# A change to a kernel

A Trainium2 kernel in raw Bass. Each change is traced through the code before it is run; then its result is given, and at the end why.

## The inputs

From the reference program:

~~~python
D_MODEL = 2048
BATCH = 1
SEQ = 256
DEPTH = 2
GRID_W = 64
CTX_LEN = 256
N_MIXERS = 2
N_ATTN = (DEPTH + N_MIXERS - 1) // N_MIXERS
N_CONV = DEPTH // N_MIXERS
DIFF_HEADS = 8
HEAD_DIM = 128
V_HEAD_DIM = 2 * HEAD_DIM
QK_WIDTH = DIFF_HEADS * 2 * HEAD_DIM
V_WIDTH = DIFF_HEADS * V_HEAD_DIM
QKV_WIDTH = 2 * QK_WIDTH + V_WIDTH
ROPE_THETA = 10000.0
Q_BLOCK = 128
CONV_W = 3
D_FF = 5632
N_MOD = 6
EPS = 1e-6
kernel_name = "hybrid_diffattn_shortconv_dit_trunk"
_drawn_inputs = setup_inputs
def setup_inputs(seed: int = 0) -> dict:
    key = jax.random.key(seed)
    ks = jax.random.split(key, 24)
    f32 = jnp.float32
    nrm = lambda k, shape, s: jax.random.normal(k, shape, f32) * s
    d = D_MODEL
    return {
        "x": nrm(ks[0], (BATCH, SEQ, d), 1.0),
        "c": nrm(ks[1], (BATCH, d), 1.0),
        "ctx": nrm(ks[2], (BATCH, CTX_LEN, d), 1.0),
        "c_ctx": nrm(ks[3], (d,), 1.0),
        "w_ada": nrm(ks[4], (DEPTH, d, N_MOD * d), 0.5 * d ** -0.5),
        "b_ada": nrm(ks[5], (DEPTH, N_MOD * d), 0.02),
        "attn_w_qkv": nrm(ks[6], (N_ATTN, d, QKV_WIDTH), d ** -0.5),
        "attn_w_o": nrm(ks[7], (N_ATTN, V_WIDTH, d), V_WIDTH ** -0.5),
        "attn_lambda_q1": nrm(ks[8], (N_ATTN, HEAD_DIM), 0.1),
        "attn_lambda_k1": nrm(ks[9], (N_ATTN, HEAD_DIM), 0.1),
        "attn_lambda_q2": nrm(ks[10], (N_ATTN, HEAD_DIM), 0.1),
        "attn_lambda_k2": nrm(ks[11], (N_ATTN, HEAD_DIM), 0.1),
        "attn_subln_gain": 1.0 + nrm(ks[12], (N_ATTN, V_HEAD_DIM), 0.02),
        "sconv_w_in": nrm(ks[13], (N_CONV, d, 3 * d), d ** -0.5),
        "sconv_conv": nrm(ks[14], (N_CONV, CONV_W, d), CONV_W ** -0.5),
        "sconv_w_out": nrm(ks[15], (N_CONV, d, d), d ** -0.5),
        "ffn_w_up": nrm(ks[16], (DEPTH, d, 2 * D_FF), d ** -0.5),
        "ffn_conv": nrm(ks[17], (DEPTH, CONV_W, 2 * D_FF), CONV_W ** -0.5),
        "ffn_w_down": nrm(ks[18], (DEPTH, D_FF, d), D_FF ** -0.5),
        "final_gain": 1.0 + nrm(ks[19], (d,), 0.02),
    }
def setup_inputs(seed=0):
    import zlib
    import numpy as np
    out = dict(_drawn_inputs(seed))
    spreads = {}
    factors = {'attn_lambda_q1': 5.025,
     'attn_lambda_k1': 6.644,
     'attn_lambda_q2': 5.146,
     'attn_lambda_k2': 4.212,
     'attn_subln_gain': 8.0,
     'final_gain': 2.919}
    for name, (base, spread) in spreads.items():
        noise = np.random.default_rng([zlib.crc32(name.encode()), seed]).standard_normal(out[name].shape)
        drawn = base * np.exp(spread * noise) if base else spread * noise
        out[name] = __import__('jax').numpy.asarray(drawn.astype(out[name].dtype))
    for name, factor in factors.items():
        out[name] = (out[name] * factor).astype(out[name].dtype)
    return out
~~~

## The kernel

This version passes the check below. Parts that the changes do not touch are left out, as marked.

~~~python
import concourse.bass as bass
from concourse import mybir
from contextlib import ExitStack
import math
F32 = mybir.dt.float32
F32R = mybir.dt.float32r
ACT = mybir.ActivationFunctionType
ALU = mybir.AluOpType
AX_X = mybir.AxisListType.X
P = 128
D = 2048
T = 256
# ... lines 13 to 26 left out
ADA_COLS = 512
ADA_SLABS = 6 * D // ADA_COLS
ADA_FIRST = 2 * D // ADA_COLS
ADA_SLOTS, ADA_SLOTS_KV = 2, 4
SHIFTS = 2
PHASES = {"k": (8, 4), "q": (8, 4), "o": (8, 4), "up0": (44, 4), "dn0": (8, 12),
          "sin": (24, 4), "so": (8, 4), "up1": (44, 4), "dn1": (8, 12)}
V_UNITS = 32
UNITS, SLABS = {}, {}
_u, _s = V_UNITS, 0
# ... lines 37 to 47 left out
ADA_WIDE = (2, 12)
# ... lines 49 to 64 left out
def ada_vec(j):
    if isinstance(j, int) and j >= 16:
        return B1 + (SH1_1, G1, SH2_1)[(j - 16) // 4] + 4 * (j % 4)
    return 4 * j + 4 * ADA_FIRST
O_FIRST = ((0, 0), (0, 1), (1, 0), (1, 1), (0, 2), (1, 2), (0, 3), (1, 3))
def task_bank(n):
# ... lines 71 to 76 stand in the diff
            w_out, w_up, conv_ffn, w_down, final_gain, ident_in, rope_cos_in, rope_sin_in, out):
    tiles = lambda w: w.rearrange("(t p) n -> p t n", p=P)
    qkv_w, o_w, in_w, out_w = tiles(w_qkv[0]), tiles(w_o[0]), tiles(w_in[0]), tiles(w_out[0])
    up_w, dn_w = [tiles(w_up[l]) for l in range(2)], [tiles(w_down[l]) for l in range(2)]
    ada_w = [tiles(w_ada[l]) for l in range(2)]
# ... lines 82 to 84 left out
    with ExitStack() as scope:
        KB = 1024
# ... lines 87 to 93 left out
        at_x = at_ada + 10 * KB
        at_small = at_x + 32 * KB + 2 * KT * SHIFTS * 4
        small = [at_small]
        def at(name, shape, dt, offset):
            return nc.alloc_sbuf_tensor_at(name, shape, dt, offset=offset)
# ... lines 99 to 106 left out
        xs = at("xs", [P, KT, 2 * T], F32R, at_x)
        xm = at("xm", [P, KT, 2 * T], F32, at_x)
        xs_sin = at("xs_sin", [P, KT, 2 * T], F32R, at_u + 32 * KB)
        xm_sin = at("xm_sin", [P, KT, 2 * T], F32, at_u + 32 * KB)
        plain_u = [at(name, [P, KT, 2, T + SHIFTS], F32R, offset)
                   for name, offset in (("u_up0", at_u), ("u_sin", at_x), ("u_up1", at_u + 32 * KB))]
# ... lines 113 to 116 left out
        ada_ring = at("ada_ring", [P, 2, 2, ADA_COLS], F32, at_ada)
        ada_sum = at("ada_sum", [P, ADA_COLS], F32, at_ada + 8 * KB)
        ada_sum_b = at("ada_sum_b", [P, ADA_COLS], F32, at_res + 6 * KB)
        ada_ring_kv = at("ada_ring_kv", [P, 2, 2, ADA_COLS], F32, at_res + 8 * KB)
        ada_slot = lambda n: ada_ring[:, n, :, :] if n < ADA_SLOTS else ada_ring_kv[:, n - ADA_SLOTS, :, :]
        x_tok = at("x_tok", [P, 2, D], F32, at_u)
        ctx_tok = at("ctx_tok", [P, 2, D], F32, at_u + 16 * KB)
# ... lines 124 to 130 stand in the diff
        vec_rows = at("vec_rows", [P, 8, P], F32, at_hi + 12 * KB)
        broad_ring = at("broad_ring", [P, 2, D], F32, at_u + 64 * KB)
        broad_sum = at("broad_sum", [P, D], F32, at_u + 80 * KB)
        mod_rows = at("mod_rows", [2, ADA_COLS], F32, at_ada + 4 * KB)
        start_sum = at("start_sum", [P, 2, ADA_COLS], F32, at_ada)
# ... lines 136 to 147 left out
        x_again = at("x_again", [P, 2, D], F32, at_x)
# ... lines 149 to 158 left out
        second_sum = {"up0": broad_sum[:, 0:ADA_COLS].rearrange("p (a n) -> p a n", a=2), "dn0": part_a[:, :, :],
                      "sin": at("sin_sum", [P, 2, T], F32, at_x)[:, :, :]}
        out_tok = at("out_tok", [P, 2, D], F32, at_x)
        ident = little("ident", [P, P])
        ones = little("ones", [P, P])
# ... lines 164 to 191 left out
        ps = scope.enter_context(nc.psum_tensor("ps", [P, 8, 512], F32))
        sem = lambda name: scope.enter_context(nc.semaphore(name))
# ... lines 194 to 210 left out
        mod_copied, mod_turned, mod_made, h_made, h_hi = (
            sem("mod_copied"), sem("mod_turned"), sem("mod_made"), sem("h_made"), sem("h_hi"))
# ... lines 213 to 215 left out
        ada_step, ada_reduced, ada_added = sem("ada_step"), sem("ada_reduced"), sem("ada_added")
# ... lines 217 to 222 left out
        xs_ready = sem("xs_ready")
# ... lines 224 to 240 left out
        def wait(eng, s, n):
            if isinstance(n, int) and n <= 0:
                return
            eng.wait_ge(s, n)
        def first(i, h):
            return isinstance(i, int) and i == 0 and h == 0
# ... lines 247 to 266 left out
        def in_up(phase, i, n):
            broad = 16 * i + n - 16 if isinstance(i, int) else -1
# ... lines 269 to 271 left out
        def _(sp):
            def ada_rows(q, col):
                return ada_w[0][:, 2 * q:2 * q + 2, col:col + ADA_COLS]
            def to_multiply(n):
                g, q = n // 8 + 1, n % 8
                wait(sp, start_used, n - 3)
                sp.dma_start(start_ring[:, n % 4, :, :], ada_rows(q, SH1 * P + g * ADA_COLS)).then_inc(start_full[n % 4], 16)
            def to_sum(n):
                g, q = n // 8 + 1, n % 8
                sp.wait_ge(start_step, 32 if n < 4 else 32 + 4 * (n - 3))
                sp.dma_start(sums_slot(n), ada_rows(q, SC1 * P + g * ADA_COLS)).then_inc(sums_full[n % 4], 16)
            def load(quad, slot, w, tile, n_tiles, col):
                wait(sp, lo_made, 4 * quad + slot - 3)
# ... lines 285 to 287 left out
            def v_unit(n):
                g, slab, k = n // 8, n % 8 // 2, n % 2
                wait(sp, lo_made, n - 3)
# ... lines 291 to 305 left out
            for n in range(28, V_UNITS):
# ... lines 307 to 344 left out
        def _(pool):
            nc.gpsimd.memset(ones[:, :], 1.0).then_inc(ones_made, 1)
# ... lines 347 to 355 left out
                loads += [(r[0:88, 2 + n, :], rows(conv_ffn[0, n])), (r[88:104, 2 + n, :], rows(conv_in[0, n])),
                          (r[0:88, 5 + n, :], rows(conv_ffn[1, n]))]
            for dst, src in loads:
                pool.dma_start(dst, src).then_inc(vecs_loaded, 16)
            assert len(loads) == 21
# ... lines 361 to 369 stand in the diff
                                   ).then_inc(ada_full[q % slots], 16)
            pool.wait_ge(first_used, 8)
            for j in range(ADA_WIDE[0]):
                for q in range(8):
                    wait(pool, ada_step, 16 * j + 2 * q - 2)
                    pool.dma_start(early_ring[:, q % 2, :, :],
                                   ada_w[0][:, 2 * q:2 * q + 2, (ADA_FIRST + j) * ADA_COLS:(ADA_FIRST + j + 1) * ADA_COLS]
                                   ).then_inc(early_full[q % 2], 16)
            wide_slab = lambda j: ada_slab(j, 0, j * ADA_COLS + ADA_FIRST * ADA_COLS, ADA_SLOTS_KV)
            wide_slab(ADA_WIDE[0])
            with pool.Fori(ADA_WIDE[0] + 1, ADA_WIDE[1]) as j:
# ... lines 381 to 383 left out
            def chunk(j, q):
                layer = 0 if j < 16 else 1
                col = (ADA_FIRST + j) * ADA_COLS if j < 16 else (0, G1 * P, SH2 * P)[(j - 16) // 4] + j % 4 * ADA_COLS
                wait(pool, ada_step, 16 * j + (2 * q + 2 - 2 * ADA_SLOTS))
                pool.dma_start(ada_slot(q % ADA_SLOTS), ada_w[layer][:, 2 * q:2 * q + 2, col:col + ADA_COLS]
                               ).then_inc(ada_full[q % ADA_SLOTS], 16)
            def broad_part(b, t):
                wait(pool, broad_step, 16 * b + t - 1)
# ... lines 392 to 415 left out
        def _(se):
# ... lines 417 to 423 left out
            def square_rows(n, loaded, tok):
                se.wait_ge(loaded, 16)
                for t in range(2):
                    wait(se, rows_squared, 2 * n + t)
# ... lines 428 to 436 left out
            def copy_rows(g):
# ... lines 438 to 441 left out
                wait(se, mod_turned, g)
                nc.scalar.activation(mod_rows[:, :], ps[0:2, 6, :], ACT.Copy).then_inc(mod_copied, 1)
            def modulate(g, m):
                se.wait_ge(mod_made, 2 * g + 2)
# ... lines 446 to 452 left out
            def hi(quad, slot, n_tiles=KU):
                se.wait_ge(raw_full[slot], 16 * quad + 16)
                wait(se, w_used, 4 * quad + slot - 3)
# ... lines 456 to 467 left out
            def keep_v(n):
                slab = n // 2
                se.wait_ge(w_used, n + 1)
                bank = task_bank(n)
                nc.scalar.activation(v_rows[:, 2 * (n % 2):2 * (n % 2) + 2, slab * VSLAB:(slab + 1) * VSLAB], ps[:, bank:bank + 2, :], ACT.Copy
                                     ).then_inc(v_kept, 1)
            for g in range(4):
                for u in range(8):
                    n = 8 * g + u
                    if n + 2 < V_UNITS:
# ... lines 478 to 482 left out
                        keep_v(n - 2)
                    if u == 6 and g < 3:
                        copy_rows(g + 1)
                    if n == 3:
# ... lines 487 to 494 stand in the diff
                if phase == "o" and isinstance(s, int) and s == 0:
                    se.wait_ge(w_used, UNITS["o"] + O_FIRST.index((0, 3)) + 1)
                else:
                    se.wait_ge(w_used, per_slab * s + (UNITS[phase] + per_slab))
                nc.scalar.activation(dst, ps[:, bank:bank + 2, 0:T], ACT.Copy).then_inc(a_copied, 1)
# ... lines 500 to 504 left out
            def k_point(k, s, h):
                if k == 2:
                    se.wait_ge(w_used, 4 * s + (UNITS["k"] + 4))
                    nc.scalar.activation(k_t[:, bass.ds(2 * s, 2), T:2 * T], ps[:, 2:4, 0:T], ACT.Copy).then_inc(ctx_copied, 1)
                    wait(se, rope_done, s)
# ... lines 510 to 516 left out
            def res_point(k, phase, s, h, n_res, per_slab=4):
                if k == 2:
                    wait(se, res_made, s + n_res)
                    copy_a(phase, s, 2 * h, y[:, :, :], per_slab)
                if k == 3:
                    se.wait_ge(res_made, s + (n_res + 1))
                    wait(se, sq_added, s + n_res)
# ... lines 524 to 532 left out
            def gained(s):
                wait(se, fin_turned, s)
# ... lines 535 to 561 left out
            def up_copy(phase, j, which, h):
                wait(se, taps_done, 2 * j + (TAPS[phase] + which))
# ... lines 564 to 576 left out
            def g_point(k, phase, j, h):
                if k == 2 and not (isinstance(j, int) and j == 0):
                    up_copy(phase, j, 0, h)
                if k == 3:
                    wait(se, act_made, j + PAIRS[phase])
                    up_mid(phase, j, 0, part_a)
            def v_up_point(k, phase, j, h):
                if k == 0:
                    up_silu(phase, j)
                if k == 2 and not (isinstance(j, int) and j == 0):
# ... lines 587 to 596 left out
            def exponentials(h, t):
                n = 2 * h + t
                se.wait_ge(neg_made, n + 1)
                wait(se, at_made, n)
# ... lines 601 to 603 left out
            def keep_a(h, t):
                n = 2 * h + t
                se.wait_ge(at_made, n + 1)
                wait(se, o_made, n - 1)
                nc.scalar.activation(a_t[:, t, :], ps[:, 6, :], ACT.Copy).then_inc(at_copied, 1)
            def square_o(h, parity):
                for t in range(2):
                    n = 2 * h + t
                    se.wait_ge(o_copied, n + 1)
                    wait(se, o_squared, n)
# ... lines 614 to 618 left out
            def gain(h):
                se.wait_ge(o_turned, h + 1)
                se.wait_ge(xs_ready, h + 8)
# ... lines 622 to 626 left out
            def attention_point(k, h, parity):
                at = lambda m: not isinstance(h, int) or 0 <= h + m < HEADS
# ... lines 629 to 643 left out
            def q_pair(i):
                for h in range(2):
                    for k in range(4):
# ... lines 647 to 649 left out
                        elif k == 2:
# ... lines 651 to 653 left out
            def keep_x(*parts):
                if parts[0] == 0:
                    se.wait_ge(ada_step, 16 * ADA_WIDE[1])
# ... lines 657 to 680 left out
            se.wait_ge(ada_added, 12)
# ... lines 682 to 727 left out
            def sin_point(k, j, h, which):
                if which == 0:
                    if k == 2 and not (isinstance(j, int) and j == 0):
                        wait(se, gx_made, j)
                        copy_a("sin", 3 * j, 2 * h, part_a[:, :, :])
                elif which == 1:
                    if k == 2 and not (isinstance(j, int) and j == 0):
                        wait(se, taps_done, j + TAPS["sin"])
                        copy_a("sin", 3 * j + 1, 2 * h, y[:, :, :])
                    if k == 3:
                        se.wait_ge(gx_made, j + 1)
                        wait(se, z_mul, j)
# ... lines 740 to 743 left out
                else:
                    if k == 2:
                        wait(se, z_made, j)
# ... lines 747 to 750 left out
            def sin_six(i):
                for n in range(6):
                    for k in range(4):
                        hi(6 * i + (UNITS["sin"] // 4 + n), k)
                        if first(i, n):
                            if k == 0:
                                se.wait_ge(ada_added, 20)
                                shift_hi(1)
                            res_point(k, "dn0", 7, 1, RES["dn0"], 12)
                        elif n % 3 == 0:
# ... lines 761 to 763 left out
                        if isinstance(i, int) and i == 0:
# ... lines 765 to 779 left out
            se.wait_ge(ada_added, ADA_LAST)
# ... lines 781 to 792 left out
        def _(ve):
# ... lines 794 to 800 left out
            for scale in (B0 + SC1, B0 + SC2):
                v = vec[:, scale:scale + 16]
                last = nc.vector.tensor_scalar(v, v, 1.0, None, ALU.add)
# ... lines 804 to 806 left out
            def norm_rows(n):
                of = slice(2 * n, 2 * n + 2)
                ve.wait_ge(rows_squared, 2 * n + 2)
                nc.vector.tensor_scalar(row_var[:, of], row_sum[:, of], 1.0 / D, EPS, ALU.mult, ALU.add).then_inc(rows_var, 1)
# ... lines 811 to 817 left out
            def turn_kept():
# ... lines 819 to 828 left out
                for scale in (B1 + SC1_1, B1 + SC2_1):
                    v = vec[:, scale:scale + 16]
                    nc.vector.tensor_scalar(v, v, 1.0, None, ALU.add)
# ... lines 832 to 837 left out
            def add_mod(col, products):
                for m, table in enumerate((vec, ctx_mod)):
                    v = table[:, col:col + 4]
                    last = nc.vector.tensor_tensor(v, v, products[:, m, :], ALU.add)
                last.then_inc(mod_made, 1)
            def low_h(g, m):
                xn, dst = ((xn_l, xs), (xn_c, cs))[m]
                ve.wait_ge(h_hi, 2 * g + (m + 1))
                nc.vector.tensor_tensor(dst[:, 4 * g:4 * g + 4, T:2 * T], xn[:, 4 * g:4 * g + 4, :],
                                        dst[:, 4 * g:4 * g + 4, 0:T], ALU.subtract).then_inc(xs_ready, 1)
            def start_chunk(g, q):
# ... lines 849 to 855 left out
                for t in (2 * q, 2 * q + 1):
                    for m in range(2):
                        w, scalar = rows[:, t % 2, :], cond[:, m, t:t + 1]
                        if t == 0:
                            wait(ve, start_reduced, g)
                            nc.vector.tensor_scalar(start_sum[:, m, :], w, scalar, None, ALU.mult).then_inc(start_step, 1)
                        else:
                            ve.wait_ge(start_step, 32 * g + 2 * t + m - 1)
                            nc.vector.scalar_tensor_tensor(out=start_sum[:, m, :], in0=w, scalar=scalar, in1=start_sum[:, m, :],
                                                           op0=ALU.mult, op1=ALU.add).then_inc(start_step, 1)
# ... lines 866 to 869 left out
            def add_mods(g):
                ve.wait_ge(start_reduced, g + 1)
                ve.wait_ge(mod_turned, g + 1)
# ... lines 873 to 889 left out
            def add_v(n):
                slab = n % 8 // 2
                ve.wait_ge(w_used, n + 1)
                bank = task_bank(n)
                v = v_rows[:, 2 * (n % 2):2 * (n % 2) + 2, slab * VSLAB:(slab + 1) * VSLAB]
                wait(ve, v_added, n - 15)
                nc.vector.tensor_tensor(v, v, ps[:, bank:bank + 2, :], ALU.add).then_inc(v_added, 1)
            def ada_chunk(j, q, sums=ada_sum, buffers=1, sum_buffers=None):
                if isinstance(j, int) and j < ADA_WIDE[0]:
                    ve.wait_ge(early_full[q % 2], 64 * j + 16 * (q // 2 + 1))
                    rows = early_ring[:, q % 2, :, :]
                elif buffers == 2:
                    slot = q % ADA_SLOTS_KV
                    ve.wait_ge(ada_full[slot], 32 * j + 16 * (q // ADA_SLOTS_KV + 1 - 2 * ADA_WIDE[0]))
                    rows = ada_slot(slot)
                else:
                    slot = q % ADA_SLOTS
                    ve.wait_ge(ada_full[slot], 64 * j + 16 * (q // ADA_SLOTS + 1 - 2 * ADA_WIDE[0] - 2 * ADA_WIDE[1]))
                    rows = ada_slot(slot)
                out = sums if len(sums.shape) == 3 else sums[:, :].rearrange("p (a n) -> p a n", a=2)
                for b in range(2):
                    t = 2 * q + b
                    w, scalar = rows[:, b, :].rearrange("p (a n) -> p a n", a=2), cond[:, 0, t:t + 1]
                    if t == 0:
                        wait(ve, ada_reduced, j + 1 - (sum_buffers or buffers))
                        nc.vector.tensor_scalar(out, w, scalar, None, ALU.mult).then_inc(ada_step, 1)
                    else:
                        ve.wait_ge(ada_step, 16 * j + t)
                        nc.vector.scalar_tensor_tensor(out=out, in0=w, scalar=scalar, in1=out,
                                                       op0=ALU.mult, op1=ALU.add).then_inc(ada_step, 1)
            def ada_add(j, bank=6, folded=None):
# ... lines 921 to 927 stand in the diff
                nc.vector.tensor_tensor(v, v, red[:, 0, :], ALU.add).then_inc(ada_added, 1)
            for g in range(4):
                for u in range(8):
                    n = 8 * g + u
                    if n + 2 < V_UNITS:
                        lo((n + 2) // 4, (n + 2) % 4)
                    if n >= 10:
                        add_v(n - 2)
                    if n == 4:
                        make_lam()
                    if g < 3:
                        for q in sums_at(u):
# ... lines 940 to 957 stand in the diff
            def ada_in_pair(phase, i, h, k):
                j = 2 * i + ADA_K
                sums = (ada_sum, ada_sum_b)[h]
                ada_chunk(j + h, 2 * k, sums, 2)
                ada_chunk(j + h, 2 * k + 1, sums, 2)
                if k == 3:
                    ada_add(j + (h - 1))
            def broad_chunk(b, t):
# ... lines 966 to 969 left out
                else:
                    ve.wait_ge(broad_step, 16 * b + t)
                    nc.vector.scalar_tensor_tensor(out=broad_sum[:, :], in0=w, scalar=scalar, in1=broad_sum[:, :],
                                                   op0=ALU.mult, op1=ALU.add).then_inc(broad_step, 1)
            def broad_point(b, m):
                if broad_chunk_at(m) is not None:
                    broad_chunk(b, broad_chunk_at(m))
                if m in BROAD_FOLDS:
# ... lines 978 to 982 left out
                    nc.vector.tensor_tensor(v, v, r, ALU.add).then_inc(broad_added, 1)
            def spread_point(phase, m):
                if spread_chunk(phase, m) is not None:
                    j, q = spread_chunk(phase, m)
                    ada_chunk(j, q, ada_sum if spread_first(phase, j) else second_sum[phase], 1, 2)
                if spread_after(phase, m, 7) is not None:
                    ada_add(spread_after(phase, m, 7))
            def add_b(n, bank, dst):
                ve.wait_ge(a_copied, n + 1)
                nc.vector.tensor_tensor(dst, dst, ps[:, bank:bank + 2, T:2 * T], ALU.add).then_inc(acc_read, 1)
            two = lambda t: t[:, :].unsqueeze(1).broadcast_to([P, 2, T])
            def rope(r, dst, n_slabs, between=None):
                if isinstance(r, int) and r == 0:
# ... lines 996 to 1003 left out
                nc.vector.tensor_tensor(dst, dst, rot[:, :, :], ALU.add).then_inc(rope_done, 1)
            def k_point(k, s, h):
                if k == 2:
                    kc = k_t[:, bass.ds(2 * s, 2), T:2 * T]
                    ve.wait_ge(ctx_copied, s + 1)
                    nc.vector.tensor_tensor(kc, kc, ps[:, 2:4, T:2 * T], ALU.add).then_inc(ctx_read, 1)
# ... lines 1010 to 1012 left out
            def q_point(s, h, head, parity):
                at = lambda m: not isinstance(head, int) or 0 <= head + m < HEADS
# ... lines 1015 to 1018 left out
            def res_point(k, phase, s, h, gate):
                if k == 2:
# ... lines 1021 to 1023 left out
                    for m in range(2):
                        r_ = res[:, bass.ds(2 * s + m, 1), :]
                        last = nc.vector.scalar_tensor_tensor(out=r_, in0=y[:, m:m + 1, :], scalar=vec[:, bass.ds(2 * s + (gate + m), 1)],
                                                              in1=r_, op0=ALU.mult, op1=ALU.add)
                    last.then_inc(res_made, 1)
                if k == 3 and not (isinstance(s, int) and s == 7):
                    n = s + RES[phase]
                    ve.wait_ge(sq_made, n + 1)
                    if isinstance(s, int) and s == 0:
                        nc.vector.tensor_copy(part_b[:, :, :], part_c[:, :, :]).then_inc(sq_added, 1)
                    else:
                        ve.wait_ge(sq_added, n)
                        nc.vector.tensor_tensor(part_b[:, :, :], part_b[:, :, :], part_c[:, :, :], ALU.add).then_inc(sq_added, 1)
# ... lines 1037 to 1050 left out
            def norm_inverse(n_norm):
                ve.wait_ge(sq_added, 8 * (n_norm + 1))
                nc.vector.tensor_scalar(part_c[:, 1, :], ps[:, 7, 0:T], 1.0 / D, EPS, ALU.mult, ALU.add).then_inc(var_made, 1)
# ... lines 1054 to 1063 left out
            def low(n_norm, n):
                dst, src = (xs_sin, xm_sin) if n_norm == 1 else (xs, xm)
                ve.wait_ge(xh_hi, n + (8 * n_norm + 1))
                for m in range(2):
                    col = 2 * n + NORMS[n_norm][1] + m
                    last = nc.vector.scalar_tensor_tensor(out=dst[:, 2 * n + m, T:2 * T], in0=src[:, 2 * n + m, T:2 * T], scalar=vec[:, col:col + 1],
                                                          in1=dst[:, 2 * n + m, 0:T], op0=ALU.add, op1=ALU.subtract)
                last.then_inc(xs_ready, 1)
# ... lines 1072 to 1095 left out
            def add_shift(n_norm, h, n, used, dst):
# ... lines 1097 to 1101 left out
                for m in range(2):
                    last = nc.vector.tensor_scalar(dst[:, m, :], dst[:, m, :], shift[h][:, m, :], None, ALU.add)
                last.then_inc(acc_read, 1)
            def taps(phase, j, which, part):
                n = j + TAPS[phase] if phase == "sin" else 2 * j + (TAPS[phase] + which)
                ve.wait_ge(taps_mid, n + 1)
                for m in range(2):
                    last = nc.vector.scalar_tensor_tensor(out=part[:, m, 1:T], in0=y[:, m, 0:T - 1],
                                                          scalar=vec[:, bass.ds(2 * j + tap_column(phase, which, m, 0), 1)],
                                                          in1=part[:, m, 1:T], op0=ALU.mult, op1=ALU.add)
                last.then_inc(taps_first, 1)
                ve.wait_ge(taps_first, n + 1)
                for m in range(2):
                    last = nc.vector.scalar_tensor_tensor(out=part[:, m, 0:T - 1], in0=y[:, m, 1:T],
                                                          scalar=vec[:, bass.ds(2 * j + tap_column(phase, which, m, 2), 1)],
                                                          in1=part[:, m, 0:T - 1], op0=ALU.mult, op1=ALU.add)
                last.then_inc(taps_done, 1)
            def g_point(k, phase, j, h):
                if k == 2 and isinstance(j, int) and j == 0:
                    add_shift(0 if phase == "up0" else 2, 0, SLABS[phase], UNITS[phase] + 4, y[:, :, :])
                elif k == 2:
# ... lines 1123 to 1125 left out
            def v_up_point(k, phase, j, h):
                if k == 2 and isinstance(j, int) and j == 0:
                    add_shift(0 if phase == "up0" else 2, 1, SLABS[phase] + 1, UNITS[phase] + 8, y[:, :, :])
                elif k == 2:
# ... lines 1130 to 1139 left out
                nc.vector.tensor_tensor(act[:, bass.ds(2 * j, 2), T:2 * T], part_a[:, :, :], act[:, bass.ds(2 * j, 2), 0:T],
                                        ALU.subtract).then_inc(act_made, 1)
            def k_pair(i):
                for h in range(2):
                    for k in range(4):
# ... lines 1145 to 1152 stand in the diff
                n = 2 * h + t
                ve.wait_ge(scores_made, 2 * n + 2)
                nc.vector.reduce_max(s_max[:, :], ps[:, 4:6, :], AX_X).then_inc(max_made, 1)
                ve.wait_ge(max_made, n + 1)
                nc.vector.tensor_scalar(s_neg[:, :], s_max[:, :], -SCALE, None, ALU.mult).then_inc(neg_made, 1)
            def combine(h, t):
# ... lines 1159 to 1166 left out
                nc.vector.scalar_tensor_tensor(out=probs[:, 0, :], in0=probs[:, 0, :], scalar=s_inv[:, 0:1],
                                               in1=probs[:, 1, :], op0=ALU.mult, op1=ALU.add).then_inc(a_made, 1)
            def keep_o(h, t, parity):
                ve.wait_ge(o_made, 2 * h + (t + 1))
                if t == 0:
                    wait(ve, o_turned, h - 1)
                nc.vector.tensor_copy(o_rows[:, parity, t, :], ps[:, 7, 0:T]).then_inc(o_copied, 1)
            def invert(h):
                ve.wait_ge(o_squared, 2 * h + 2)
                v = o_sum[:, :, bass.ds(h, 1)]
                nc.vector.tensor_scalar(v, v, 1.0 / T, EPS, ALU.mult, ALU.add).then_inc(o_var, 1)
# ... lines 1178 to 1186 left out
            def low_o(h):
                ve.wait_ge(o_hi, h + 1)
                nc.vector.tensor_tensor(heads_out[:, bass.ds(2 * h, 2), T:2 * T], o_feat[:, :, :], heads_out[:, bass.ds(2 * h, 2), 0:T],
                                        ALU.subtract).then_inc(xs_ready, 1)
            def attention_point(k, h, parity, begun=False):
                at = lambda m: not isinstance(h, int) or 0 <= h + m < HEADS
# ... lines 1193 to 1212 left out
            def q_pair(i):
                for h in range(2):
                    for k in range(4):
# ... lines 1216 to 1218 left out
                        elif k == 2:
                            q_point(2 * i + (h - 1), 1 - h, 2 * i + (h - 2), h)
                        if first(i, 0) and 4 * h + k == 3:
                            ada_add(ADA_O - 1)
# ... lines 1223 to 1247 left out
            def o_pair(i):
                for h in range(2):
                    for k in range(4):
# ... lines 1251 to 1256 left out
                        if n == 23:
                            ada_add(ADA_O)
# ... lines 1259 to 1261 left out
            def up(phase, last_res, n_norm):
                def four(i):
                    for p in range(2):
                        for h in range(2):
                            for k in range(4):
                                n = 8 * p + 4 * h + k
                                lo(4 * i + (UNITS[phase] // 4 + 2 * p + h), k)
                                if isinstance(i, int) and i == 0:
# ... lines 1270 to 1274 left out
                                elif h == 0:
# ... lines 1276 to 1312 left out
            def sin_point(k, j, h, which):
                n = 3 * j + (SLABS["sin"] + which)
                plain = isinstance(j, int) and j == 0
# ... lines 1316 to 1340 left out
            def sin_six(i):
                for n in range(6):
                    for k in range(4):
# ... lines 1344 to 1350 left out
                        elif n % 3 == 0:
# ... lines 1352 to 1359 left out
            def so_pair(i):
                for h in range(2):
                    for k in range(4):
# ... lines 1363 to 1368 left out
                        if n in (16, 31):
                            ada_add(ADA_SO + n // 31)
# ... lines 1371 to 1382 left out
            for t in range(2):
                last = nc.vector.tensor_scalar(row_var[:, t:t + 1], ps[:, 6 + t, 0:1], 1.0 / D, EPS, ALU.mult, ALU.add)
# ... lines 1385 to 1391 left out
        def _(pe):
            mm = nc.tensor.matmul
# ... lines 1394 to 1398 left out
            def turn_tokens(n, tok, parts=range(8)):
                pe.wait_ge(rows_normed, 2 * n + 2)
                for i in parts:
                    wait(pe, (xn_kept, ctx_kept)[n], i - 1)
# ... lines 1403 to 1407 left out
            def multiply(q, rows):
                for t in range(2):
                    last = mm(ps[0:2, 6, :], cond[:, :, 2 * q + t], rows[:, t, :],
# ... lines 1411 to 1421 left out
            def make_mods(g):
                pe.wait_ge(mod_copied, g + 1)
                wait(pe, mod_made, 2 * g)
                for t in range(4):
                    last = nc.tensor.transpose(ps[:, 7, 8 + 2 * t:10 + 2 * t], mod_rows[:, P * t:P * t + P], ident[0:2, 0:2])
                last.then_inc(mod_turned, 1)
                pe.wait_ge(start_step, 32 * g + 32)
                for m in range(2):
                    for t in range(4):
                        last = mm(ps[:, 7, 4 * m + t:4 * m + t + 1], start_sum[:, m, P * t:P * t + P], ones[:, 0:1], start=True, stop=True)
# ... lines 1432 to 1448 left out
            def v_half(n, g, slab, k):
                task, src = 8 * g + 2 * slab + n, (xs, cs)[n]
                bank, u = task_bank(task), 8 * g + 2 * slab + k
                pe.wait_ge(lo_made, u + 1)
                for t in range(2):
                    tile = 4 * g + 2 * k + t
                    for row in range(2):
                        x_hi = src[:, tile, P * row:P * row + P]
                        x_lo = src[:, tile, T + P * row:T + P * row + P]
                        mm(ps[:, bank + row, :], x_hi, hi_wide[:, u % 4, t, :], start=(k == 0 and t == 0), stop=False)
                        mm(ps[:, bank + row, :], x_hi, lo_wide[:, u % 4, t, :], start=False, stop=False)
                        last = mm(ps[:, bank + row, :], x_lo, hi_wide[:, u % 4, t, :], start=False, stop=(k == 1 and t == 1))
                if n == 1:
                    last.then_inc(w_used, 1)
            def ada_reduce(j, sums=ada_sum, bank=6):
                pe.wait_ge(ada_step, 16 * j + 16)
                wait(pe, ada_added, j)
# ... lines 1466 to 1472 stand in the diff
            def broad_turn(b, m):
                if m not in BROAD_TURNS:
                    return
                g = BROAD_TURNS.index(m)
# ... lines 1477 to 1483 left out
            def spread_reduce(phase, m):
                j = spread_after(phase, m, 2)
                if j is not None:
                    ada_reduce(j, ada_sum if spread_first(phase, j) else second_sum[phase])
            for g in range(4):
                for e in range(16):
# ... lines 1490 to 1495 left out
                    if slab == 0 and k == 0:
                        pe.wait_ge(xs_ready, 2 * g + n + 1)
# ... lines 1498 to 1501 left out
                    elif k == 0 and task >= 11:
                        pe.wait_ge(v_added, task - 10)
                    v_half(n, g, slab, k)
                    if g < 3 and e % 3 > 0 and e < 12:
                        multiply_next(8 * g + 2 * (e // 3) + e % 3 - 1)
# ... lines 1507 to 1523 stand in the diff
                for src, bank in ((xs, 4 * h), (cs, 2)):
                    if src is cs and k == 0:
                        if first(i, h):
                            pe.wait_ge(v_added, 24)
                        else:
                            pe.wait_ge(ctx_read, 2 * i + h)
                    for t in range(4):
                        for m in range(2):
                            cols = slice(P * m, P * m + P)
                            mm(ps[:, bank + m, :], w_hi[:, k, t, cols], src[:, 4 * k + t, :], start=(k == 0 and t == 0), stop=False)
                            last = mm(ps[:, bank + m, 0:T], w_lo[:, k, t, cols], src[:, 4 * k + t, 0:T], start=False, stop=(k == 3 and t == 3))
                last.then_inc(w_used, 1)
            def unit(quad, slot, bank, src, tile, n_tiles, is_first, is_last):
                pe.wait_ge(lo_made, 4 * quad + (slot + 1))
                for t in range(n_tiles):
                    for m in range(2):
                        cols = slice(P * m, P * m + P)
                        mm(ps[:, bank + m, :], w_hi[:, slot, t, cols], src[:, tile + t, :],
                           start=(is_first and t == 0), stop=False)
                        last = mm(ps[:, bank + m, 0:T], w_lo[:, slot, t, cols], src[:, tile + t, 0:T],
                                  start=False, stop=(is_last and t == n_tiles - 1))
                last.then_inc(w_used, 1)
            def plain_unit(n_norm, quad, slot, bank):
                u = plain_u[n_norm]
                pe.wait_ge(lo_made, 4 * quad + (slot + 1))
                for t in range(4):
                    for m in range(2):
                        cols, acc = slice(P * m, P * m + P), ps[:, bank + m, 0:T + SHIFTS]
                        mm(acc, w_hi[:, slot, t, cols], u[:, 4 * slot + t, 0, :], start=(slot == 0 and t == 0), stop=False)
                        mm(acc, w_hi[:, slot, t, cols], u[:, 4 * slot + t, 1, :], start=False, stop=False)
                        last = mm(acc, w_lo[:, slot, t, cols], u[:, 4 * slot + t, 0, :], start=False, stop=(slot == 3 and t == 3))
# ... lines 1555 to 1565 left out
            def sum_squares(n_norm):
                pe.wait_ge(sq_added, 8 * n_norm + 7)
                for m in range(2):
                    mm(ps[:, 7, 0:T], ones[:, :], part_b[:, m, :], start=(m == 0), stop=False)
                pe.wait_ge(sq_made, 8 * (n_norm + 1))
                for m in range(2):
                    last = mm(ps[:, 7, 0:T], ones[:, :], part_c[:, m, :], start=False, stop=(m == 1))
                last.then_inc(sq_added, 1)
            def k_pair(i):
                for h in range(2):
                    if first(i, h):
                        pe.wait_ge(v_added, 23)
                    else:
                        wait(pe, acc_read, 2 * i + (h - 1))
                    for k in range(4):
                        k_unit(i, h, k)
                        if k == 0:
                            ada_reduce(2 * i + (ADA_K + h - 1), (ada_sum_b, ada_sum)[h])
            loop(pe, 4, k_pair)
            def scores(h, t, parity):
# ... lines 1586 to 1588 left out
                wait(pe, exp_done, 2 * n)
                for b in range(2):
                    mm(ps[:, 4 + b, :], q_head[:, parity, b, P * t:P * t + P], k_t[:, bass.ds(2 * h + b, 1), :],
                       start=True, stop=True).then_inc(scores_made, 1)
            def turn_a(h, t):
                n = 2 * h + t
                pe.wait_ge(a_made, n + 1)
                wait(pe, at_copied, n)
# ... lines 1597 to 1599 left out
            def weigh(h, t):
                n = 2 * h + t
                pe.wait_ge(at_copied, n + 1)
                wait(pe, o_copied, n)
                for k in range(4):
                    last = mm(ps[:, 7, 0:T], a_t[:, t, P * k:P * k + P], v_rows[:, k, bass.ds(T * h, T)],
# ... lines 1606 to 1614 left out
            def attention_point(k, h, parity):
                at = lambda m: not isinstance(h, int) or 0 <= h + m < HEADS
                if k == 0 and at(0):
                    if isinstance(h, int) and h == 0:
                        pe.wait_ge(ada_added, ADA_O)
# ... lines 1620 to 1626 left out
                if k == 2:
                    if at(0):
                        wait(pe, o_gained, h - 1)
# ... lines 1630 to 1634 left out
            def q_pair(i):
                for h in range(2):
                    if first(i, h):
                        pe.wait_ge(acc_read, SLABS["q"] - 1)
                    elif first(i, h - 1):
# ... lines 1640 to 1642 left out
                    for k in range(4):
                        unit(2 * i + (UNITS["q"] // 4 + h), k, 2 * h, xs, 4 * k, 4, k == 0, k == 3)
                        if first(i, 0) and 4 * h + k == 0:
                            ada_reduce(ADA_O - 1, ada_sum_b)
                        attention_point(k, 2 * i + (h - 2), h)
            pair_loop(pe, q_pair)
            def turn_x(*parts):
                pe.wait_ge(xt_loaded, 16)
                for n in parts:
                    wait(pe, xt_kept, n - 1)
# ... lines 1653 to 1657 left out
            def o_unit(n):
                slab, k = O_FIRST[n]
                pe.wait_ge(xs_ready, 8 + 2 * (k + 1))
# ... lines 1661 to 1686 left out
            def narrow(phase, i, src, ready):
                for h in range(2):
                    if first(i, h - 1):
                        pe.wait_ge(acc_read, SLABS[phase])
                    elif not first(i, h):
                        pe.wait_ge(acc_read, 2 * i + (SLABS[phase] + h - 1))
                    for k in range(4):
# ... lines 1694 to 1697 left out
                        if phase == "o" and n == 8 + 22:
                            ada_reduce(ADA_O)
# ... lines 1700 to 1703 left out
            def up(phase, n_ready, n_norm):
                plain_slabs(phase, n_norm)
                def four(i):
                    for p in range(2):
                        for h in range(2):
# ... lines 1709 to 1712 left out
                            for k in range(4):
                                if first(i, g - 2):
                                    pe.wait_ge(xs_ready, n_ready + 2 * (k + 1))
# ... lines 1716 to 1721 left out
            def turn_rows(s, h):
                pe.wait_ge(fin_gained, s + 1)
                wait(pe, fin_kept, s - 1)
# ... lines 1725 to 1752 left out
            def sin_six(i):
                for n in range(6):
# ... lines 1755 to 1757 left out
                    for k in range(4):
                        if first(i, n - 2):
                            pe.wait_ge(xs_ready, 24 + 2 * (k + 1))
# ... lines 1761 to 1824 left out
~~~

## The check

Each version is built for the chip and then run in the instruction-level simulator with its race detector on. The run must end, and the outputs must be finite and agree with the reference within bounds. A version can fail by a data race, a semaphore race, a deadlock, NaN or inf, wrong values, a read of memory that it has not written, or a refusal by the build. The simulator fills memory that was never written with NaN and refuses most reads of bytes that still belong to an earlier tile.

## Change 1, to the kernel above

~~~diff
--- before.py
+++ after.py
@@ -71,6 +71,8 @@
     return 2 * (n % 3)
 def sums_at(u):
     return ((0,), (1,), (2, 3), (4,), (5,), (6,), (7,), ())[u]
+def wide_at(u):
+    return ((0,), (1, 2, 3), (4, 5), (6, 7), (8, 9), (10, 11, 12), (13, 14), (15,))[u]
 def down_tiles(k):
     return (4 * k, 4) if k < 8 else (32 + 3 * (k - 8), 3)
 def program(nc, x, c, ctx_in, c_ctx, w_ada, b_ada, w_qkv, w_o, lq1, lk1, lq2, lk2, subln, w_in, conv_in,
@@ -124,7 +126,7 @@
         xn_l = at("xn_l", [P, KT, T], F32, at_res)
         xn_c = at("xn_c", [P, KT, T], F32, at_u + 32 * KB)
         early_ring = at("early_ring", [P, 2, 2, ADA_COLS], F32, at_u + 80 * KB)
-        early_sum = at("early_sum", [P, ADA_COLS], F32, at_x + 16 * KB)
+        early_sum = ada_sum
         start_ring = at("start_ring", [P, 4, 2, ADA_COLS], F32, at_u + 48 * KB)
         first_x = at("first_x", [P, 8, 2, ADA_COLS], F32, at_x)
         first_c = at("first_c", [P, 8, 2, ADA_COLS], F32, at_u + 64 * KB)
@@ -361,9 +363,13 @@
             def ada_slab(j, layer, col, slots=ADA_SLOTS):
                 for q in range(8):
                     if isinstance(j, int) and j == ADA_WIDE[0] and q == 0:
-                        pool.wait_ge(xs_ready, 8)
+                        pool.wait_ge(start_reduced, 4)
+                        pool.wait_ge(mod_turned, 4)
+                        pool.wait_ge(xs_ready, 5)
                         pool.dma_start(rope_cos[:, :], rope_cos_in).then_inc(rope_loaded, 16)
                         pool.dma_start(rope_sin[:, :], rope_sin_in).then_inc(rope_loaded, 16)
+                    if isinstance(j, int) and j == ADA_WIDE[0] and q == 3:
+                        pool.wait_ge(xs_ready, 7)
                     wait(pool, ada_step, 16 * j + (2 * q + 2 - 2 * slots))
                     pool.dma_start(ada_slot(q % slots),
                                    ada_w[layer][:, 2 * q:2 * q + 2, bass.ds(col, ADA_COLS)]
@@ -487,8 +493,6 @@
                         se.wait_ge(lam_summed, 1)
                         nc.scalar.activation(lam_exp[:, :], ps[:, 7, 16:18], ACT.Exp).then_inc(lam_exped, 1)
                     if u == 7 and g < 3:
-                        if g == 1:
-                            se.wait_ge(ada_reduced, ADA_WIDE[0])
                         modulate(g + 1, 0)
                         modulate(g + 1, 1)
             def copy_a(phase, s, bank, dst, per_slab=4):
@@ -921,7 +925,7 @@
                 ve.wait_ge(ada_reduced, j + 1)
                 v = vec[:, bass.ds(ada_vec(j), 4)]
                 if isinstance(j, int) and j < ADA_WIDE[0]:
-                    nc.vector.tensor_tensor(v, v, ps[:, bank, 0:4], ALU.add).then_inc(ada_added, 1)
+                    nc.vector.tensor_tensor(v, v, ps[:, bank, 20:24], ALU.add).then_inc(ada_added, 1)
                     return
                 nc.vector.reduce_sum(red[:, 0, :], ps[:, bank, :].rearrange("p (t n) -> p t n", t=4), AX_X).then_inc(ada_folded, 1)
                 ve.wait_ge(ada_folded, j + (1 - ADA_WIDE[0]) if folded is None else folded)
@@ -940,18 +944,16 @@
                             start_chunk(g + 1, q)
                     if n == 1:
                         low_h(0, 1)
+                    if g in (1, 2) and u == 0:
+                        ada_add(g - 1, 7)
                     if g < 2:
                         ada_chunk(g, u, early_sum)
-                        if g == 1 and u == 2:
-                            ada_add(0, 7)
                     elif g == 3:
-                        for q in range(max(0, 2 * u - 1), 2 * u + 1 if u < 7 else 16):
+                        for q in wide_at(u):
                             ada_chunk(2 + q // 8, q % 8, (ada_sum, ada_sum_b)[q // 8], 2)
-                        if u == 6:
+                        if u == 5:
                             ada_add(2)
                     if g < 3 and u == 7:
-                        if g == 1:
-                            ada_add(1, 7)
                         add_mods(g + 1)
                         low_h(g + 1, 0)
                         low_h(g + 1, 1)
@@ -1145,8 +1147,9 @@
                         lo(2 * i + (UNITS["k"] // 4 + h), k)
                         if not first(i, h):
                             k_point(k, 2 * i + (h - 1), 1 - h)
-                        elif k < 2:
-                            add_v(V_UNITS - 2 + k)
+                        elif k == 0:
+                            add_v(V_UNITS - 2)
+                            add_v(V_UNITS - 1)
                         ada_in_pair("k", i, h, k)
             loop(ve, 4, k_pair)
             def row_max(h, t):
@@ -1466,7 +1469,7 @@
                 for t in range(4):
                     cols = sums[:, t // 2, t % 2 * P:t % 2 * P + P] if len(sums.shape) == 3 else sums[:, P * t:P * t + P]
                     if isinstance(j, int) and j < ADA_WIDE[0]:
-                        last = mm(ps[:, bank, t:t + 1], cols, ones[:, 0:1], start=True, stop=True)
+                        last = mm(ps[:, bank, 20 + t:21 + t], cols, ones[:, 0:1], start=True, stop=True)
                     else:
                         last = nc.tensor.transpose(ps[:, bank, P * t:P * t + P], cols, ident[:, :])
                 last.then_inc(ada_reduced, 1)
@@ -1507,17 +1510,13 @@
                     if 8 * g + e == 4:
                         pe.wait_ge(lam_multiplied, 1)
                         mm(ps[:, 7, 16:18], ones[:, :], lam_prod[:, :], start=True, stop=True).then_inc(lam_summed, 1)
-                    if g == 1 and e == 1:
-                        ada_reduce(0, early_sum, 7)
-                    if g == 1 and e == 12:
-                        ada_reduce(1, early_sum, 7)
+                    if g < 2 and e == 15:
+                        ada_reduce(g, early_sum, 7)
                     if g < 3 and e == 12:
                         if g == 0:
                             pe.wait_ge(lam_exped, 1)
-                        if g == 1:
-                            pe.wait_ge(ada_added, 2)
                         make_mods(g + 1)
-                    if g == 3 and e == 11:
+                    if g == 3 and e == 9:
                         ada_reduce(2)
             def k_unit(i, h, k):
                 pe.wait_ge(lo_made, 8 * i + (UNITS["k"] + 4 * h + k + 1))
~~~

### Trace

1. Hunks in order.
- `wide_at(u)` is a new table of chunk numbers for group 3.
- `early_sum` moves from at_x+16 KB to the bytes of `ada_sum`, at_ada+8 KB.
- The Pool queue's `xs_ready` 8 wait becomes `start_reduced` 4, `mod_turned` 4 and `xs_ready` 5, with `xs_ready` 7 before q=3.
- ScalarE loses its `ada_reduced` wait before `modulate(2, ...)`.
- `ada_add` reads `ps[:, bank, 20:24]` instead of 0:4 for slabs 0 and 1.
- The VectorE loop: `ada_add(g - 1, 7)` at u=0 of g=1 and 2; slabs 2 and 3 follow `wide_at`; `ada_add(2)` at u=5.
- `k_pair`: both last `add_v` calls run at k=0.
- The PE's reduce writes columns 20..23.
- The PE loop: `ada_reduce(g, early_sum, 7)` at e=15 of g=0 and 1; the `ada_added` 2 wait before `make_mods(2)` is gone; `ada_reduce(2)` moves to e=9.

2. `wide_at`. The rows list 0; 1,2,3; 4,5; 6,7; 8,9; 10,11,12; 13,14; 15. All sixteen appear once and in order, so `ada_step` runs from 32 to 64 as before. Slab 2 ends at u=3 with `ada_step` 48.

3. `early_sum = ada_sum`. Bytes at_ada+8..10 KB. `start_sum` takes 0..4 KB, `mod_rows` 4..6 KB, and `ada_ring` 0..8 KB. None of these overlaps 8..10 KB. Does slab 1 overwrite slab 0 too soon? `ada_chunk(1, 0)` waits `ada_reduced` 1+1-1=1, which is the PE's reduce of slab 0. Does slab 2 overwrite slab 1 too soon? Its wait with buffers=2 is only `ada_reduced` 1, but VectorE ran `ada_add(1, 7)` at g=2, u=0, which waits `ada_reduced` 2. Closed by that line. The old location lay in `xs`, which explains the removed ScalarE wait; its reason goes with the move.

4. Pool waits. Ring slot 0 covers `start_sum`, freed by `start_reduced` 4; slot 1 covers `mod_rows`, freed by `mod_turned` 4. Slot 2 is at_res+8..12 KB, tiles 8..11 of `xn_l`. Their last reader is `low_h(2, 0)`, the fifth `xs_ready` increment after (0,0), (0,1), (1,0), (1,1). Slot 3 is tiles 12..15, read by `low_h(3, 0)`, the seventh, and the q==3 wait asks 7. All four counts fit. The placement of `rope_cos` and `rope_sin` is left out, so their earlier load cannot be settled here.

5. PSUM columns. Bank 7 holds 0..7 for the `start_sum` products, 8..15 for the turned rows, 16..17 for lambda, and now 20..23. The bytes are disjoint, and each matmul is a lone start=True, stop=True, so cleared bits harm no sum. The Trainium skill's PSUM page, however, says a TensorE write and a VectorE access to the same bank and quadrant at once collide even at disjoint columns. Ordering by bank is therefore the question.

6. Bank 7 in group 0. PE order: e=12 runs `make_mods(1)`, which increments `mod_turned` and then issues the `start_sum` matmuls; e=13, 14 and 15 run `v_half`; then `ada_reduce(0, early_sum, 7)` waits:
`pe.wait_ge(ada_step, 16 * j + 16)` = 16, and `wait(pe, ada_added, j)` = 0, which is skipped. It then writes bank 7.
VectorE order at n=7: `ada_chunk(0, 7, early_sum)` brings `ada_step` to 16; next `add_mods(1)` waits `start_reduced` 2 and `mod_turned` 2 and adds the products from bank 7 into `vec` and `ctx_mod`. The products' read is in left-out lines, but `make_mods` writes them only to `ps[:, 7, 0:16]`, so `add_mods` has to take them from there.
Does anything make the reduce wait for `add_mods(1)`? `ada_step` 16 comes before `add_mods(1)` on VectorE, so it does not.

7. Could another PE wait cover it? The visible waits in `v_half` at e=15 are `lo_made` u+1, at most 8. VectorE makes the eighth `lo` at n=5 (n+2=7), two trips before n=7. The `xs_ready` 2g+n+1 wait belongs to slab 0 and asks at most 2 in group 0. The `v_added` wait needs task >= 11, while e=15 has task 7. `mod_made` 4, from `add_mods(1)`, is awaited only by the next `make_mods(2)` at g=1, e=12. The few left-out lines between choose the slab and bank waits; none printed reaches `add_mods(1)`.

8. How it stood before: `ada_reduce(0)` came at g=1, e=1, after e=0 had waited `xs_ready` 3. That increment is `low_h(1, 0)`, later on VectorE than `add_mods(1)`, so the bank was idle. For slab 1 the old `ada_add(1, 7)` preceded `add_mods(2)`, with `make_mods(2)` held by `ada_added` 2. The `lam_exped` wait before `make_mods(1)` also guards columns 16:18 against writes at 0..15, which is protection by bank only. The new e=15 reduce has no counterpart.

9. Group 1 repeats it. `ada_reduce(1)` waits `ada_step` 32 and `ada_added` 1. VectorE reaches `ada_step` 32 at n=15 just before `add_mods(2)`, and `ada_added` 1 came at n=8. The PE may again write columns 20..23 while VectorE reads the mods in the same bank.

10. Other direction: `ada_add(0, 7)` reads bank 7 at n=8; the next PE write there is `make_mods(2)` at g=1, e=12. The `mod_made` 4 wait alone precedes n=8, but `v_half` by e=11 needs slab 2's last unit, u=8+5=13, so `lo_made` 14, made at n=11 after the n=8 add. Closed. The same holds for `ada_add(1, 7)` at n=16 against `make_mods(3)`.

11. `ada_reduce(2)` at e=9 of group 3 needs `ada_step` 48, reached at n=27. VectorE's `lo` up to n=27 needs `w_used` from earlier units only. Bank 6's last `copy_rows` is ordered through `mod_copied` before `make_mods(3)`. `ada_add(2)` at u=5 waits `ada_reduced` 3, and PE e=9 needs no later `lo` than that. No cycle appears.

12. `k_pair`. `add_v(30)` and `add_v(31)` give `v_added` 23 and 24; the PE waits 23 and 24 before writing banks 0 and 2. They need `w_used` 31 and 32, which the PE gives before `k_unit`. No cycle.

13. Weighing. Space, operands, counts and the SBUF reuse close; values would be unaffected by column placement. The unclosed fault is bank 7: the PE's `ada_reduce(0, early_sum, 7)` at g=0, e=15 against `add_mods(1)`. The PE is released by the very increment after which VectorE starts that read. It is met first in group 0, and again in group 1. The forecast is a PSUM bank conflict reported by the race detector.

Verdict before the run: it fails with a data race (chance of passing: 12 in 100).

### Result

The version failed with a data race.

~~~text
PsumBankConflict: PSUM bank conflict (core 0): PE WRITE(ps) and the earlier DVE READ(ps) both use PSUM bank 7, partitions 0-31, and nothing orders them: the earlier instruction is DVE instruction #128 and engine PE is only synchronized with DVE instructions through #124.
Prior Instruction I-6053 : DVE TensorTensor out=[dt.float32@ctx_mod_105_set+4:[[32, 128], [1, 4]]] in=[dt.float32@ctx_mod_105_set+4:[[32, 128], [1, 4]], dt.float32@ps_set+3593:[[4096, 128], [2, 4]]] op=AluOpType.add  update:S[mod_made]++1
Current Instruction I-11632 :  PE Matmult wait:S[ada_step]>=16 out=[dt.float32@ps_set+3604:[[4096, 128], [1, 1]]] in=[dt.float32@ones_102_set:[[128, 128], [1, 1]], dt.float32@ada_sum_61_set:[[512, 128], [1, 128]]] start_tensor_calc=True stop_tensor_calc=True tile_size=(128, 128) tile_position=(0, 0) 
~~~

## Trying a fix

Step 6 found this. The PE write `ps_set+3604` is bank 7, column 20, with `ada_step` 16; VectorE's #128 reads turned rows from column 9 into `ctx_mod`. Each reduce needs `mod_made` `2 * g + 4`; step 9's group 1 case gets the same wait.

~~~diff
--- before.py
+++ after.py
@@ -1512,4 +1512,5 @@
                         mm(ps[:, 7, 16:18], ones[:, :], lam_prod[:, :], start=True, stop=True).then_inc(lam_summed, 1)
                     if g < 2 and e == 15:
+                        pe.wait_ge(mod_made, 2 * g + 4)
                         ada_reduce(g, early_sum, 7)
                     if g < 3 and e == 12:
~~~

The waits ask 4 and 6, the totals after `add_mods(1)` and `add_mods(2)`, so both reads of bank 7 precede the reduces. No cycle appears: `make_mods` runs at e=12, and the `lo` and `add_v` calls at n=7 and n=15 need only `w_used` counts already given by e=15. The main risk is a second fault that the first hid, above all the earlier rope loads, whose placement is left out. Passing is likely. Chance of passing: 84 in 100.

The patched version passed the check.

The run confirms that the wait for 4 in group 0 orders the reported pair, and the wait for 6 orders the same two accesses in group 1; the patched version was not run on a chip. The try named an `add_v` call at n=7, but `add_v` runs in that loop only from n=10, so at n=7 there is only the `lo` call; the finding of no cycle stands. It cures the fault and keeps every hunk of the change. It gives up only the overlap of each reduce with `add_mods(g + 1)`. Group 1's wait was not tested alone. The reduce could instead go after the `xs_ready` wait at the next group's e=0.

## Why change 1 failed

PSUM accesses by two engines must be ordered by bank and quadrant, as the Trainium skill's PSUM page says. Before the change, the `xs_ready` wait at g=1, e=0 put `ada_reduce(0)` after `add_mods(1)`.

A chip can be harmed: that page measured a TensorE write against VectorE accesses in one bank and quadrant as `PSUM_COLLISION`, even at disjoint columns, with wrong read data. This kernel on a chip: not run.

The trace in hindsight. The forecast was right. Steps 6 and 7 decided it: `ada_step` 16 precedes `add_mods(1)`, and no printed PE wait reaches it.

Step 7 is false in "is awaited only by the next `make_mods(2)`": ScalarE's `modulate(1, m)` also waits 2·1+2 = 4. On the PE the claim holds among the printed lines.

Step 6 spoke of the products, columns 0..7, and rested on left-out lines for that read; the message names the turned rows instead, in the same `add_mods(1)`. The message settles that `add_mods(1)` reads bank 7; it does not show the read of the products. Step 7 also left unprinted slab and bank waits open; the message's #124 settles that none of them covered the read.

No run tested step 9's repeat in group 1 alone; the patched version orders it with `mod_made` 6. Step 4 left the rope tables' placement open; it is still not printed, but the patched version passed with the earlier loads.

To carry over. When an access to a PSUM bank that other work shares is added or moved, list every read and write by another engine in the same bank and quadrants, and check that each one is ordered against it, even at disjoint columns. A semaphore raised just before such an access does not cover it.
